# Block order, row-statistics matmul order, late modulation GEMM and output stores in the closing phase of the hybrid layer step

A Trainium2 kernel in Tile, reviewed for correctness before it was run.

## The reference

~~~python
import functools
import jax, jax.numpy as jnp
from jax import lax
import numpy as np
D_MODEL = 1024
BATCH = 1
SEQ = 1024
DEPTH = 1
DEC_BATCH = 8
DEC_SEQ = 4
PAST_LEN = 1024
PAGE_SIZE = 128
N_HEADS = 8
HEAD_DIM = 64
ATT_WIDTH = N_HEADS * HEAD_DIM
CONV_WIDTH = 512
CONV_K = 31
FFN_HIDDEN = -(-8 * D_MODEL // (3 * 256)) * 256
Q_BLOCK = 128
FORGET_BIAS = 7.0
EPS = 1e-6
NEG_INF = -1e30
Q_OFF = 0
K_OFF = Q_OFF + ATT_WIDTH
V_OFF = K_OFF + ATT_WIDTH
F_OFF = V_OFF + ATT_WIDTH
GLU_OFF = F_OFF + N_HEADS
GA_OFF = GLU_OFF + 2 * CONV_WIDTH
GB_OFF = GA_OFF + D_MODEL
N_IN = GB_OFF + D_MODEL
kernel_name = 'fox_conformer_gated_hybrid_step'
def _rmsnorm(x, g):
    xf = x.astype(jnp.float32)
    y = xf * lax.rsqrt(jnp.mean(xf * xf, axis=-1, keepdims=True) + EPS)
    return (y * g.astype(jnp.float32)).astype(x.dtype)
def _layernorm(x, g, b):
    xf = x.astype(jnp.float32)
    mu = jnp.mean(xf, axis=-1, keepdims=True)
    var = jnp.mean(jnp.square(xf - mu), axis=-1, keepdims=True)
    y = (xf - mu) * lax.rsqrt(var + EPS) * g.astype(jnp.float32) + b.astype(jnp.float32)
    return y.astype(x.dtype)
def _fox_prompt(q, k, v, logf):
    B, S = q.shape[0], q.shape[1]
    nb = S // Q_BLOCK
    scale = HEAD_DIM ** -0.5
    kf = k.astype(jnp.float32)
    vf = v.astype(jnp.float32)
    C = lax.cumsum(logf.astype(jnp.float32), axis=1)
    Ck = jnp.transpose(C, (0, 2, 1))
    qb = jnp.swapaxes(q.reshape(B, nb, Q_BLOCK, N_HEADS, HEAD_DIM), 0, 1)
    Cb = jnp.swapaxes(C.reshape(B, nb, Q_BLOCK, N_HEADS), 0, 1)
    kpos = jnp.arange(S)
    def one_block(args):
        qi, Ci, i = args
        s = jnp.einsum('bqhd,bkhd->bhqk', qi.astype(jnp.float32), kf) * scale
        s = s + jnp.transpose(Ci, (0, 2, 1))[..., None] - Ck[:, :, None, :]
        qpos = i * Q_BLOCK + jnp.arange(Q_BLOCK)
        s = jnp.where(kpos[None, :] <= qpos[:, None], s, NEG_INF)
        p = jax.nn.softmax(s, axis=-1)
        return jnp.einsum('bhqk,bkhd->bqhd', p, vf)
    o = lax.map(one_block, (qb, Cb, jnp.arange(nb)))
    return jnp.swapaxes(o, 0, 1).reshape(B, S, N_HEADS, HEAD_DIM).astype(q.dtype)
def _fox_sample(q, k, v, logf, k_past, v_past, logf_past):
    P = k_past.shape[1]
    T = q.shape[1]
    scale = HEAD_DIM ** -0.5
    qf = q.astype(jnp.float32)
    Cn = jnp.transpose(lax.cumsum(logf.astype(jnp.float32), axis=1), (0, 2, 1))
    R = lax.cumsum(logf_past.astype(jnp.float32), axis=1, reverse=True)
    R = jnp.concatenate([R[:, 1:], jnp.zeros_like(R[:, :1])], axis=1)
    R = jnp.transpose(R, (0, 2, 1))
    s_past = jnp.einsum('bthd,bshd->bhts', qf, k_past.astype(jnp.float32)) * scale
    s_past = s_past + Cn[..., None] + R[:, :, None, :]
    s_new = jnp.einsum('bthd,bshd->bhts', qf, k.astype(jnp.float32)) * scale
    s_new = s_new + Cn[..., None] - Cn[:, :, None, :]
    s_new = jnp.where(jnp.tril(jnp.ones((T, T), dtype=bool)), s_new, NEG_INF)
    p = jax.nn.softmax(jnp.concatenate([s_past, s_new], axis=-1), axis=-1)
    o = (jnp.einsum('bhts,bshd->bthd', p[..., :P], v_past.astype(jnp.float32))
         + jnp.einsum('bhts,bshd->bthd', p[..., P:], v.astype(jnp.float32)))
    return o.astype(q.dtype)
def _depthwise_causal_conv(u_pad, w, b):
    y = lax.conv_general_dilated(u_pad, w[:, None, :].astype(u_pad.dtype), window_strides=(1,),
                                 padding='VALID', dimension_numbers=('NWC', 'WIO', 'NWC'),
                                 feature_group_count=CONV_WIDTH)
    return y + b.astype(u_pad.dtype)
def _layer(x, c, lw, attend, conv_left):
    (rms1_g, rms2_g, w_ada, b_ada, w_in, b_in, dw_w, dw_b, ln_g, ln_b,
     w_pa, w_pb, b_pb, w_o, w_ffn_in, w_ffn_out) = lw
    B, L = x.shape[0], x.shape[1]
    mod = jax.nn.silu(c) @ w_ada + b_ada
    sh1, sc1, g1, sh2, sc2, g2 = jnp.split(mod, 6, axis=-1)
    h = _rmsnorm(x, rms1_g) * (1 + sc1[:, None, :]) + sh1[:, None, :]
    z = h @ w_in + b_in
    q = z[..., Q_OFF:K_OFF].reshape(B, L, N_HEADS, HEAD_DIM)
    k = z[..., K_OFF:V_OFF].reshape(B, L, N_HEADS, HEAD_DIM)
    v = z[..., V_OFF:F_OFF].reshape(B, L, N_HEADS, HEAD_DIM)
    logf = jax.nn.log_sigmoid(z[..., F_OFF:GLU_OFF].astype(jnp.float32))
    glu_a, glu_b = jnp.split(z[..., GLU_OFF:GA_OFF], 2, axis=-1)
    gate_a = jax.nn.sigmoid(z[..., GA_OFF:GB_OFF])
    gate_b = jax.nn.sigmoid(z[..., GB_OFF:N_IN])
    o = attend(q, k, v, logf)
    y_a = o.reshape(B, L, ATT_WIDTH) @ w_pa
    u = glu_a * jax.nn.sigmoid(glu_b)
    u_pad = jnp.concatenate([conv_left.astype(u.dtype), u], axis=1)
    y_b = _depthwise_causal_conv(u_pad, dw_w, dw_b)
    y_b = jax.nn.silu(_layernorm(y_b, ln_g, ln_b)) @ w_pb + b_pb
    m = gate_a * y_a + gate_b * y_b
    x = x + g1[:, None, :] * (m @ w_o)
    h2 = _rmsnorm(x, rms2_g) * (1 + sc2[:, None, :]) + sh2[:, None, :]
    f_gate, f_up = jnp.split(h2 @ w_ffn_in, 2, axis=-1)
    x = x + g2[:, None, :] * ((jax.nn.silu(f_gate) * f_up) @ w_ffn_out)
    return x, k, v, logf, u_pad[:, -(CONV_K - 1):]
def setup_inputs(seed: int = 0) -> dict:
    key = jax.random.key(seed)
    ks = jax.random.split(key, 32)
    f32 = jnp.float32
    n_pages = PAST_LEN // PAGE_SIZE
    n_used = DEC_BATCH * n_pages
    n_phys = n_used + (n_used + 3) // 4
    def nrm(k, shape, fan_in, gain=1.0):
        return jax.random.normal(k, shape, f32) * (gain * fan_in ** -0.5)
    def small(k, shape):
        return 0.02 * jax.random.normal(k, shape, f32)
    def gain(k, shape):
        return 1.0 + 0.1 * jax.random.normal(k, shape, f32)
    page_table = jax.random.permutation(ks[0], n_phys)[:n_used].reshape(DEC_BATCH, n_pages).astype(jnp.int32)
    b_in = small(ks[1], (DEPTH, N_IN)).at[:, F_OFF:GLU_OFF].add(FORGET_BIAS)
    return {
        'x_prompt': jax.random.normal(ks[2], (BATCH, SEQ, D_MODEL), f32),
        'x_sample': jax.random.normal(ks[3], (DEC_BATCH, DEC_SEQ, D_MODEL), f32),
        'c_prompt': jax.random.normal(ks[4], (BATCH, D_MODEL), f32),
        'c_sample': jax.random.normal(ks[5], (DEC_BATCH, D_MODEL), f32),
        'cache_k': jax.random.normal(ks[6], (DEPTH, n_phys, PAGE_SIZE, N_HEADS, HEAD_DIM), f32),
        'cache_v': jax.random.normal(ks[7], (DEPTH, n_phys, PAGE_SIZE, N_HEADS, HEAD_DIM), f32),
        'cache_logf': jax.nn.log_sigmoid(FORGET_BIAS + 0.5 * jax.random.normal(ks[8], (DEPTH, n_phys, PAGE_SIZE, N_HEADS), f32)),
        'state_conv': 0.5 * jax.random.normal(ks[9], (DEPTH, DEC_BATCH, CONV_K - 1, CONV_WIDTH), f32),
        'page_table': page_table,
        'rms1_g': gain(ks[10], (DEPTH, D_MODEL)),
        'rms2_g': gain(ks[11], (DEPTH, D_MODEL)),
        'w_ada': nrm(ks[12], (DEPTH, D_MODEL, 6 * D_MODEL), D_MODEL, 0.5),
        'b_ada': small(ks[13], (DEPTH, 6 * D_MODEL)),
        'w_in': nrm(ks[14], (DEPTH, D_MODEL, N_IN), D_MODEL),
        'b_in': b_in,
        'dw_w': nrm(ks[15], (DEPTH, CONV_K, CONV_WIDTH), CONV_K),
        'dw_b': small(ks[16], (DEPTH, CONV_WIDTH)),
        'ln_g': gain(ks[17], (DEPTH, CONV_WIDTH)),
        'ln_b': small(ks[18], (DEPTH, CONV_WIDTH)),
        'w_pa': nrm(ks[19], (DEPTH, ATT_WIDTH, D_MODEL), ATT_WIDTH),
        'w_pb': nrm(ks[20], (DEPTH, CONV_WIDTH, D_MODEL), CONV_WIDTH),
        'b_pb': small(ks[21], (DEPTH, D_MODEL)),
        'w_o': nrm(ks[22], (DEPTH, D_MODEL, D_MODEL), D_MODEL),
        'w_ffn_in': nrm(ks[23], (DEPTH, D_MODEL, 2 * FFN_HIDDEN), D_MODEL),
        'w_ffn_out': nrm(ks[24], (DEPTH, FFN_HIDDEN, D_MODEL), FFN_HIDDEN),
        'final_g': gain(ks[25], (D_MODEL,)),
    }
def reference(x_prompt, x_sample, c_prompt, c_sample, cache_k, cache_v, cache_logf, state_conv,
              page_table, rms1_g, rms2_g, w_ada, b_ada, w_in, b_in, dw_w, dw_b, ln_g, ln_b,
              w_pa, w_pb, b_pb, w_o, w_ffn_in, w_ffn_out, final_g):
    B, S = x_prompt.shape[0], x_prompt.shape[1]
    DB = x_sample.shape[0]
    n_pages = page_table.shape[1]
    P = n_pages * PAGE_SIZE
    xp, xs = x_prompt, x_sample
    kp_l, vp_l, lp_l, cp_l, ks_l, vs_l, ls_l, cs_l = [], [], [], [], [], [], [], []
    for l in range(DEPTH):
        lw = (rms1_g[l], rms2_g[l], w_ada[l], b_ada[l], w_in[l], b_in[l], dw_w[l], dw_b[l],
              ln_g[l], ln_b[l], w_pa[l], w_pb[l], b_pb[l], w_o[l], w_ffn_in[l], w_ffn_out[l])
        zero_left = jnp.zeros((B, CONV_K - 1, CONV_WIDTH), xp.dtype)
        xp, k_p, v_p, lf_p, c_p = _layer(xp, c_prompt, lw, _fox_prompt, zero_left)
        kp_l.append(k_p.reshape(B, S // PAGE_SIZE, PAGE_SIZE, N_HEADS, HEAD_DIM))
        vp_l.append(v_p.reshape(B, S // PAGE_SIZE, PAGE_SIZE, N_HEADS, HEAD_DIM))
        lp_l.append(lf_p.reshape(B, S // PAGE_SIZE, PAGE_SIZE, N_HEADS))
        cp_l.append(c_p)
        k_past = cache_k[l][page_table].reshape(DB, P, N_HEADS, HEAD_DIM)
        v_past = cache_v[l][page_table].reshape(DB, P, N_HEADS, HEAD_DIM)
        lf_past = cache_logf[l][page_table].reshape(DB, P, N_HEADS)
        attend_s = functools.partial(_fox_sample, k_past=k_past, v_past=v_past, logf_past=lf_past)
        xs, k_s, v_s, lf_s, c_s = _layer(xs, c_sample, lw, attend_s, state_conv[l])
        ks_l.append(k_s)
        vs_l.append(v_s)
        ls_l.append(lf_s)
        cs_l.append(c_s)
    y_prompt = _rmsnorm(xp, final_g)
    y_sample = _rmsnorm(xs, final_g)
    return (y_prompt, y_sample,
            jnp.stack(kp_l), jnp.stack(vp_l), jnp.stack(lp_l), jnp.stack(cp_l),
            jnp.stack(ks_l), jnp.stack(vs_l), jnp.stack(ls_l), jnp.stack(cs_l))
_drawn_inputs = setup_inputs
def setup_inputs(seed=0):
    import zlib
    import numpy as np
    out = dict(_drawn_inputs(seed))
    spreads = {}
    factors = {'cache_k': 6.342,
     'cache_v': 5.42,
     'cache_logf': 48.292,
     'dw_b': 8.0,
     'ln_g': 4.904,
     'ln_b': 30.589,
     'b_pb': 8.0}
    for name, (base, spread) in spreads.items():
        noise = np.random.default_rng([zlib.crc32(name.encode()), seed]).standard_normal(out[name].shape)
        drawn = base * np.exp(spread * noise) if base else spread * noise
        out[name] = __import__('jax').numpy.asarray(drawn.astype(out[name].dtype))
    for name, factor in factors.items():
        out[name] = (out[name] * factor).astype(out[name].dtype)
    return out
~~~

## The kernel before

This version passed the check below.

Parts that the change does not touch are left out, as marked.

~~~python
from contextlib import ExitStack, nullcontext
import numpy as np
import concourse.bass as bass
import concourse.tile as tile
from concourse import mybir
from concourse._compat import with_exitstack
F32 = mybir.dt.float32
F32R = mybir.dt.float32r
I32 = mybir.dt.int32
AF = mybir.ActivationFunctionType
OP = mybir.AluOpType
PSUM = bass.MemoryType.PSUM
DRAM = bass.MemoryType.DRAM
P = 128
D = 1024
NP = 1024
DB, DT = 8, 4
NS = DB * DT
T = NP + NS
H, HD = 8, 64
CW, KC = 512, 31
KL = KC - 1
FF = 2816
NPG = 8
NPHYS = 80
KD = D // P
HT = FF // P
EPS = 1e-6
NEG = -1e30
CH = ((0, 384), (384, 384), (768, 288))
HS = 264
SUP = 2 * HS
CW3 = T // 3
ENDS = ((0, 352), (352, 352), (704, 352))
NF = 4
NK = 2
NHB = 3
NR = 3
OW = 150
QB = 5
ON = 150
KS = 2
NHR = 8
HF = 2
UW = KL + NP + DB * (KL + DT)
V_RMS1, V_RMS2, V_FIN, V_BPB = 0, 8, 16, 24
V_DWB, V_LNG, V_LNB = 32, 36, 40
V_BQ, V_BK, V_BA, V_BB, V_BGA, V_BGB = 44, 48, 52, 56, 60, 68
V_ADA, V_DW = 76, 124
V_N = V_DW + 4 * KC
C_ID, C_ONE, C_MASK, C_SEL, C_BT, C_BSEL, C_TJ, C_HM, C_NM, C_BM, C_TR = (
    0, 128, 256, 384, 640, 672, 928, 932, 940, 944, 960)
C_N = 964
def _consts():
    c = np.zeros((P, C_N), np.float32)
    c[:, C_ID:C_ID + P] = np.eye(P)
    c[:, C_ONE:C_ONE + P] = 1.0
    i = np.arange(P)
    c[:, C_MASK:C_MASK + P] = np.where(i[None, :] > i[:, None], -NEG, 0.0)
    hp, bb, h2, t = i // 32, i // 8 % 4, i // 4 % 2, i % 4
    for g in range(2):
        b, h = 4 * g + bb, 2 * hp + h2
        c[b * 8 + h, C_SEL + g * P + i] = 1.0
        for j in range(4):
            c[b * 4 + j, C_BSEL + g * P + i] = 1.0
        c[i, C_BM + g * 8 + b] = 1.0
    r = np.arange(NS)
    c[:NS, C_BT:C_BT + NS] = (r[:, None] // 4 == r[None, :] // 4) & (r[:, None] <= r[None, :])
    c[r, C_TJ + r % 4] = 1.0
    c[i, C_HM + 2 * hp + h2] = 1.0
    c[:, C_NM:C_NM + 4] = np.where(np.arange(4)[None, :] > t[:, None], NEG, 0.0)
    c[i, C_TR + t] = 1.0
    return c
@with_exitstack
def hybrid_step(ctx, tc, xT, cT, vec, bvf, con, stT, ptab, ptabr, kcT, vc, lfc, w_ada, w_in, w_vfa, w_vfb,
# ... lines 76 to 78 left out
    def mkpool(**kw):
        return tc.alloc_tile_pool(reuse_waits="tile", **kw)
    cst = mkpool(name="cst", bufs=1)
    wp = mkpool(name="wp", bufs=1)
    ap = mkpool(name="ap", bufs=1, side="right")
    dram = ctx.enter_context(tc.tile_pool(name="dram", bufs=1, space=DRAM))
    psp = ctx.enter_context(tc.tile_pool(name="psp", bufs=1, space=PSUM))
    mm_tags = ["mm", "S"]
    def ps_mm():
        mm_tags.append(mm_tags.pop(0))
        return psp.tile([P, 512], F32, name="mm", tag=mm_tags[-1], bufs=2)
    def ps_s():
        return psp.tile([P, 512], F32, name="pss", tag="S", bufs=2)
    def ps_tr():
        return psp.tile([P, 512], F32, name="ptr", tag="tr", bufs=2)
    st_tags = ["st", "pv"]
    def ps_st():
        st_tags.append(st_tags.pop(0))
        return psp.tile([P, 512], F32, name="pst", tag=st_tags[-1], bufs=1)
    def ps_pv():
        return psp.tile([P, 512], F32, name="ppv", tag="pv", bufs=1)
    def ev(pool_, tag, bufs, shape=(P, 384)):
        return pool_.tile(list(shape), F32, name=tag, tag=tag, bufs=bufs)
    C = cst.tile([P, C_N], F32, name="con")
    V = cst.tile([P, V_N], F32, name="vec")
    cTt = cst.tile([P, KD, 32], F32, name="cT")
    mod = cst.tile([P, 48, 9], F32, name="mod")
    gP = cst.tile([P, 2, KD], F32, name="gP")
    gS = cst.tile([P, 2, KD, DB], F32, name="gS")
# ... lines 108 to 114 left out
    def load_x(c):
        o, n = CH[c]
        t = x0.tile([P, KD, n], F32, name=f"x{c}")
        in_order(sp.dma_start(t, xT[:, KD * o:KD * (o + n)].rearrange("p (k n) -> p k n", k=KD)))
        xt.append(t)
    act.activation(cTt, cTt, AF.Silu)
    wap = mkpool(name="wap", bufs=1, side="right")
    def ada(i, pl, tag, bufs, psum):
        ps = psum()
        for k in range(KD):
            w = pl.tile([P, KD, P], F32, name="wa", tag=tag, bufs=bufs).rearrange("p a b -> p (a b)")
            d = sp.dma_start(w, w_ada[k * P:(k + 1) * P, i * 1024:(i + 1) * 1024])
            if i < 2:
                in_order(d)
            for g in range(4):
                pe.matmul(ps[32 * g:32 * g + 32, :256], cTt[:, k, :], w[:, g * 256:(g + 1) * 256],
                          start=(k == 0), stop=(k == KD - 1))
        with tc.high_priority() if i < 2 else nullcontext():
            s = ev(wp, "gev", 4)
            d = act.copy(s[:, :256], ps[:, :256])
            if i == 1:
                in_order(d)
            pt = psum()
            for q in range(2):
                pe.transpose(pt[:, q * P:(q + 1) * P], s[:, q * P:(q + 1) * P], ident)
            src = pt[:, :256].rearrange("p (q g r) -> p g q r", q=2, g=4)[:, :, :, 0:9]
            b = V[:, V_ADA + i * 8:V_ADA + i * 8 + 8].rearrange("p (g q) -> p g q", g=4)
            dve.tensor_tensor(mod[:, i * 8:(i + 1) * 8, :].rearrange("p (g q) r -> p g q r", g=4),
                              src, b.unsqueeze(3).broadcast_to([P, 4, 2, 9]), OP.add)
            if i == 1:
                gains(0, V_RMS1, 8)
    def gains(i, vcol, sc):
        g = V[:, vcol:vcol + KD]
        dve.scalar_tensor_tensor(gP[:, i, :], mod[:, sc:sc + KD, 0], 1.0, g, op0=OP.add, op1=OP.mult)
        dve.scalar_tensor_tensor(gS[:, i, :, :], mod[:, sc:sc + KD, 1:9], 1.0,
                                 g.unsqueeze(2).broadcast_to([P, KD, DB]), op0=OP.add, op1=OP.mult)
    def rstd(s, n, denom):
        nb = -(-n // P)
        nf = n // P
        v = sm.tile([P, 5], F32, name="rv", tag="rv", bufs=2)
        if n % P:
            pool.memset(v, 1.0)
        ps = ps_st()
        s = s if isinstance(s, list) else [s]
        for b in range(nb):
            m = min(P, n - b * P)
            for i, part in enumerate(s):
                pe.matmul(ps[:m, b:b + 1], part[:, b * P:b * P + m], ones[:, 0:1], start=(i == 0),
                          stop=(i == len(s) - 1))
        dve.tensor_scalar(v[:, :nf], ps[:, :nf], 1.0 / denom, EPS, OP.mult, OP.add)
        if n % P:
            dve.tensor_scalar(v[:n % P, nf:nb], ps[:n % P, nf:nb], 1.0 / denom, EPS, OP.mult, OP.add)
        v = v[:, :nb]
        y = sm.tile([P, 5], F32, name="ry", tag="ry", bufs=2)[:, :nb]
        t = sm.tile([P, 5], F32, name="rt", tag="rt", bufs=2)[:, :nb]
        dve.tensor_scalar(t.bitcast(I32), v.bitcast(I32), 1, None, OP.logical_shift_right)
        dve.tensor_scalar(y.bitcast(I32), t.bitcast(I32), -1.0, float(0x5F3759DF), OP.mult, OP.add)
        for _ in range(3):
            dve.tensor_tensor(t, y, y, OP.mult)
            dve.scalar_tensor_tensor(t, t, -0.5, v, op0=OP.mult, op1=OP.mult)
            dve.scalar_tensor_tensor(y, t, 1.5, y, op0=OP.add, op1=OP.mult)
        dg = sm.tile([P, 400], F32, name="dg", tag="dg", bufs=1)
        prs = []
        for b in range(nb):
            m = min(P, n - b * P)
            if b % 4 == 0:
                prs.append(ps_st())
            d, to = b % 3 * P, b % 4 * P
            dve.tensor_scalar(dg[:m, d:d + m], ident[:m, :m], y[:m, b:b + 1], None, OP.mult)
            pe.matmul(prs[-1][:, to:to + m], ones[:m, :], dg[:m, d:d + m], start=True, stop=True)
        return prs if n > 512 else prs[0]
    def sumsq(tiles, n):
        s = sm.tile([P, 400], F32, name="ssum", tag="ssum", bufs=2)
        for i, t in enumerate(tiles):
            if i == 0:
                act.activation(s[:, :n], t, AF.Square)
            else:
                q = ev(sm, "sq", 2, (P, 400))
                act.activation(q[:, :n], t, AF.Square)
                dve.tensor_tensor(s[:, :n], s[:, :n], q[:, :n], OP.add)
        return s
    A = {}
    def act_tiles(c):
        n = CH[c][1] + 2 * (c == 2)
        return (ap.tile([P, KD, n], F32R, name=f"ah{c}", tag=f"ah{c}", bufs=1),
                ap.tile([P, KD, n], F32R, name=f"al{c}", tag=f"al{c}", bufs=1))
    def modulate(c, x, pr, i, sh, pl, eng, extra=False):
        o, n = CH[c]
        npr = min(n, NP - o)
        ah, al = A[c] = act_tiles(c)
        for k in range(KD):
# ... lines 206 to 254 left out
    def split_w(src, nk, eng=dve, pl=wp, tags=("wh", "wl"), bufs=2, q=sp, pinned=False):
        raw = wp.tile([P, KD, P], F32, name="wr", tag="wr", bufs=3)
        wh, wl = [pl.tile([P, KD * P], F32R, name=nm, tag=tg, bufs=bufs)[:, :KD * P].rearrange(
            "p (k n) -> p k n", n=P) for nm, tg in zip(("wh", "wl"), tags)]
        d = q.dma_start(raw[:, :nk, :], src.rearrange("p (k n) -> p k n", n=P))
        if pinned:
            in_order(d)
        step = 8 if pinned else nk
        for k in range(0, nk, step):
            r = slice(k, min(k + step, nk))
            d = act.copy(wh[:, r, :], raw[:, r, :])
            if pinned:
# ... lines 267 to 280 left out
    def gemm_a(w, c, ps=None):
        ps = ps_mm() if ps is None else ps
        ah, al = A[c]
        gemm(ps, w, lambda k: (ah[:, k, :CH[c][1]], al[:, k, :CH[c][1]]), KD, CH[c][1])
# ... lines 285 to 291 left out
    pr = rstd_x(0)
    ada(1, wap, "wa", 5, ps_tr)
    normalise(0, pr)
    first = []
# ... lines 296 to 305 left out
    load_x(2)
    ada(0, wap, "wa", 5, ps_tr)
    wap.release()
    in_order(sp.dma_start(C[:, C_MASK:], con[:, C_MASK:]))
    qp = None
    qkD = [[[dram.tile([P, NP], F32, name=f"qkD{p}{w}{r}") for r in range(2)] for w in range(2)] for p in range(4)]
    def qk_out(p, what, c, ps, b=None):
        o, n = CH[c]
        npr = min(n, NP - o)
        t = ev(wp, "gev", 4)
        hi = qp.tile([P, 384], F32R, name="qkh", tag="qkh", bufs=QB)
        lo = qp.tile([P, 384], F32R, name="qkl", tag="qkl", bufs=QB)
# ... lines 318 to 333 left out
    qs = cst.tile([P, 4, NS], F32, name="qs")
    ks = cst.tile([P, 4, NS], F32, name="ks")
    bqk = cst.tile([P, 2, 4], F32, name="bqk")
# ... lines 337 to 341 left out
    for c in range(2):
        for i, w in enumerate(first):
            ps = gemm_a(w, c)
            early[c, i] = ev(w0p, "early", 8)
# ... lines 346 to 351 left out
    for i, w in enumerate(first):
        ps = ps_mm()
        ah, al = A[2]
        n = CH[2][1]
        gemm(ps, w, lambda k: (ah[:, k, :], al[:, k, :]), KD, n + 2)
        p, what = divmod(i, 2)
        b = sm.tile([P, 1], F32, name="bsh", tag="bsh", bufs=4)
# ... lines 359 to 369 left out
    tabr = lfp.tile([DB * NPG, 1], I32, name="tabr")
    sp.dma_start(tabr, ptabr)
    Lg = lfp.tile([64, H * P], F32, name="Lg")
    pool.indirect_dma_start(out=Lg, out_offset=None, in_=lfc,
                            in_offset=bass.IndirectOffsetOnAxis(ap=tabr[:, :1], axis=0))
    lfD = dram.tile([DB, NPG, H, P], F32, name="lfD")
    act.dma_start(lfD.rearrange("b j h s -> (b j) (h s)"), Lg)
    RR = rrp.tile([64, NP + 1], F32, name="RR")
# ... lines 378 to 381 left out
    Vs = ap2.tile([NS, CW], F32, name="Vs")
    lgf = ap2.tile([P, 9, H], F32, name="lgf")
    fz = ap2.tile([P, 9, H], F32, name="fz")
    Cq = ap2.tile([P, 8, H], F32, name="Cq")
    acD = [dram.tile([P, T], F32, name=f"acD{ct}") for ct in range(4)]
    cvD = [dram.tile([P, T], F32, name=f"cvD{ct}") for ct in range(4)]
    oD = [dram.tile([P, T], F32, name=f"oD{p}") for p in range(4)]
    vD = [dram.tile([P, 8, 2, P], F32, name=f"vD{p}") for p in range(4)]
# ... lines 390 to 396 left out
    gD = [[dram.tile([P, T], F32, name=f"gD{w}_{j}") for j in range(KD)] for w in range(2)]
    def gate_steps(i, *wq):
        which, j = divmod(i, KD)
        w = w_in_tile(16 + i, *wq)
        for c in range(3):
            o, n = CH[c]
            ps = ps_mm()
            ah, al = A[c]
            for k in range(KD):
                mm3(ps, w, k, KD, ah[:, k, :n], al[:, k, :n], n)
                if k < KD - 1:
                    yield
            t = ev(wp, "gev", 4)
            vcol = (V_BGA, V_BGB)[which] + j
            act.activation(t[:, :n], ps[:, :n], AF.Identity, bias=V[:, vcol:vcol + 1])
# ... lines 412 to 416 left out
    def glu(ct):
        u = cvp.tile([P, UW], F32, name="u", tag="u", bufs=2)
# ... lines 419 to 430 left out
        for c in range(3):
            o, n = CH[c]
            npr = min(n, NP - o)
            ps = gemm_a(wa, c)
            ba = V[:, V_BA + ct:V_BA + ct + 1]
# ... lines 436 to 443 left out
        with tc.high_priority(offset=-3000):
            a = cvp.tile([P, T], F32, name="acc", tag="acc", bufs=2)
# ... lines 446 to 451 left out
            pr = cvp.tile([P, DB, KC], F32, name="cpr", tag="cpr", bufs=2)
# ... lines 453 to 458 left out
    vfb = big.tile([P, 520], F32, name="vfb", tag="mrow", bufs=1)
    sp.dma_start(vfb, bvf.broadcast_to([P, 520]))
    pool.memset(fz, 0.0)
    for half, (src, w0, nw) in enumerate(((w_vfa, 0, 256), (w_vfb, 256, 264))):
        raw = big.tile([P, KD, nw], F32, name="vr", tag="big", bufs=4)
        sp.dma_start(raw, src.rearrange("p (k n) -> p k n", k=KD))
        wh = big.tile([P, KD, nw], F32R, name="vh", tag="big", bufs=4)
        wl = big.tile([P, KD, nw], F32R, name="vl", tag="big", bufs=4)
# ... lines 467 to 471 left out
        for i in range(9):
            c, b = i // 3, i % 3
            m = P if i < 8 else NS
            ah, al = A[c]
            ps = ps_mm()
            for k in range(KD):
                th, tl = ah[:, k, b * P:b * P + m], al[:, k, b * P:b * P + m]
                pe.matmul(ps[:m, :nw], th, wh[:, k, :], start=(k == 0), stop=False)
                pe.matmul(ps[:m, :nw], th, wl[:, k, :], start=False, stop=False)
                pe.matmul(ps[:m, :nw], tl, wh[:, k, :], start=False, stop=(k == KD - 1))
            dst = ev(wp, "gev", 4)[:, :256] if i < 8 else Vs[:, w0:w0 + 256]
            dve.tensor_tensor(dst, ps[:m, :256], vfb[:m, w0:w0 + 256], OP.add)
            if i < 8:
                act.dma_start(vO[:, i * CW + w0:i * CW + w0 + 256], dst)
                vs_ = dst.rearrange("p (a h d) -> p a h d", a=2, h=2)
                vh = big.tile([P, 2, 2, P], F32R, name="vhl", tag="vhl", bufs=2)
# ... lines 488 to 496 left out
    e = sm.tile([P, 72], F32, name="lge")
    d = sm.tile([P, 72], F32, name="lgd")
    s2 = sm.tile([P, 72], F32, name="lgs")
    dve.scalar_tensor_tensor(e, fl, -1.0, fl, op0=OP.mult, op1=OP.min)
    act.activation(e, e, AF.Exp)
    dve.tensor_scalar(d, e, 2.0, None, OP.add)
# ... lines 503 to 508 left out
    dve.scalar_tensor_tensor(d, d, 1.0, e, op0=OP.add, op1=OP.mult)
    dve.tensor_scalar(lo, fl, 0.0, None, OP.min)
    dve.scalar_tensor_tensor(lo, d, -2.0, lo, op0=OP.mult, op1=OP.add)
    act.dma_start(lfO, lo)
    L = big.tile([64, NPG, P], F32, name="L", tag="big", bufs=4)
# ... lines 514 to 521 left out
    tab = dcp.tile([1, DB * NPG], I32, name="tab")
    sp.dma_start(tab, ptab)
    rows = dcp.tile([P, NP], F32, name="rows", tag="L", bufs=1)
# ... lines 525 to 529 left out
    crow = dcp.tile([P, NP + DT], F32, name="crow", tag="dt", bufs=1)[:, :NP]
    dve.tensor_tensor_scan(crow[:H, :], rows[:H, :], rows[:H, :], 0.0, OP.add, OP.bypass)
    cD = dram.tile([H, NP], F32, name="cD")
# ... lines 533 to 537 left out
    def load_page(eng, dst, src, b, j):
        i = b * NPG + NPG - 1 - j
        ins = nc.cur_bb.bb.instructions
        n0 = len(ins)
        r = eng.value_load(tab[0:1, i:i + 1], min_val=0, max_val=NPHYS - 1)
        eng.dma_start(dst, src[bass.ds(r, 1), :, :].rearrange("o p n -> (o p) n"))
        for x in nc.cur_bb.bb.instructions[n0:]:
            tc.stamp_issue_order_token(x, f"pages{eng is pool}")
    def load_k(b, half):
        t = dcp.tile([P, 4, 4, P], F32, name="kt", tag="kv", bufs=4)
# ... lines 548 to 550 left out
    def load_v(g, j):
        t = dcp.tile([P, 4, CW], F32, name="vt", tag="kv", bufs=4)
# ... lines 553 to 555 left out
    Q4 = dcp.tile([P, 2, 4, 4, 32], F32, name="Q4")
# ... lines 557 to 565 left out
    cn = dcp.tile([NS, H], F32, name="cn")
    dve.tensor_copy(cn, pc[:NS, :H])
    cx = dcp.tile([NS, DT, H], F32, name="cx")
    dve.tensor_tensor(cx, cn.unsqueeze(1).broadcast_to([NS, DT, H]),
                      C[:NS, C_TJ:C_TJ + 4].unsqueeze(2).broadcast_to([NS, DT, H]), OP.mult)
    def decode_group(g):
# ... lines 572 to 574 left out
        w4 = dcp.tile([P, DT, H], F32, name="w4", tag="w4", bufs=1)
        dve.tensor_tensor(w4, pc[:, :DT * H].rearrange("p (t h) -> p t h", h=H),
                          C[:, C_HM:C_HM + H].unsqueeze(1).broadcast_to([P, DT, H]), OP.mult)
        cn4 = dcp.tile([P, DT], F32, name="cn4", tag="cn4", bufs=1)
        dve.tensor_reduce(cn4, w4, mybir.AxisListType.X, OP.add)
        ct = dcp.tile([P, 2 * DT], F32, name="ct", tag="ct", bufs=1)
        dve.tensor_tensor(ct[:, :DT], cn4, C[:, C_TR:C_TR + 4], OP.mult)
        cr = sm.tile([P, 4], F32, name="cr", tag="st", bufs=6)
# ... lines 583 to 587 left out
        for half in range(2):
            pe.matmul(pss[half], sel, RR[:, half * 512:half * 512 + 512], start=True, stop=False,
                      skip_group_check=True)
        for bb in range(4):
            b = 4 * g + bb
            for half in range(2):
                kt = load_k(b, half)
                for hp in range(4):
                    pe.matmul(pss[half][32 * hp:32 * hp + 32, :], Q4[:, g, hp, bb, :],
                              kt[:, :, hp, :], start=False, stop=(bb == 3),
                              skip_group_check=True)
            for hp in range(4):
                pe.matmul(psn[32 * hp:32 * hp + 32, 0:DT], Q4[:, g, hp, bb, :], ks[:, hp, b * DT:(b + 1) * DT],
                          start=(bb == 0), stop=(bb == 3))
        t = dcp.tile([P, NP + DT], F32, name="dt", tag="dt", bufs=1)
# ... lines 603 to 612 left out
        pT = dcp.tile([P, NPG, P], F32, name="pT", tag="L", bufs=1)
# ... lines 614 to 620 left out
        pn = dcp.tile([P, DB, DT], F32, name="pn", tag="pn", bufs=1)
# ... lines 622 to 625 left out
        pTn = dcp.tile([NS, P], F32, name="pTn", tag="pTn", bufs=1)
# ... lines 627 to 636 left out
        od = dcp.tile([P, CW], F32, name="od", tag="dt", bufs=1)
# ... lines 638 to 641 left out
        os_ = dcp.tile([P, 4, 4, DT], F32, name="os", tag="os", bufs=1)
# ... lines 643 to 661 left out
    def conv_ln(c):
# ... lines 663 to 668 left out
        s = sm.tile([P, 400], F32, name="lnsum", tag="ssum", bufs=2)
# ... lines 670 to 686 left out
    identr = ap2.tile([P, P], F32R, name="identr")
    maskr = ap2.tile([P, P], F32R, name="maskr")
# ... lines 689 to 692 left out
    def ptile(c2):
        if c2 > 1:
            return atp.tile([P, NP], F32, name="px", tag="px", bufs=4)
        return atp.tile([P, 512], F32, name="py", tag="py", bufs=4)
    def softmax_rows(h, i, t, ck, q, k, kl):
        n = P * (i + 1)
        m = sm.tile([P, 4], F32, name="mx", tag="mx", bufs=6)
        prev = 3e38
        qb = slice(i * P, (i + 1) * P)
        for nm, s0 in enumerate(range(0, n, 512)):
            w = min(512, n - s0)
            ps = ps_s()
            pe.matmul(ps[:, :w], q[:, qb], k[:, s0:s0 + w], start=True, stop=False)
# ... lines 706 to 708 left out
            dve.tensor_tensor_reduce(out=t[:, s0:s0 + w], in0=ps[:, :w], in1=ck[:, s0:s0 + w], scale=1.0, scalar=prev,
                                     op0=OP.add, op1=OP.min, accum_out=m[:, nm:nm + 1])
            prev = m[:, nm:nm + 1]
        cq = Cq[:, i, h:h + 1]
        st = sm.tile([P, 4], F32, name="st", tag="st", bufs=6)
# ... lines 714 to 722 left out
    def load_head(h):
# ... lines 724 to 726 left out
        def head_tile(name, dt=F32R):
            return atl.tile([P, NP], dt, name=name, tag=f"{name}{h2}", bufs=1)
# ... lines 729 to 741 left out
    def weighted(h, c2, pr):
# ... lines 743 to 745 left out
        def turn(kb2):
            pt = ps_tr()
            th = atp.tile([P, 512], F32R, name="pth", tag="pth", bufs=3)
            tl = atp.tile([P, 512], F32R, name="ptl", tag="ptl", bufs=3)
            slots = [(0, 0, 0), (0, 1, P)] + ([(1, 1, 2 * P)] if kb2 == c2 else [(1, 0, 2 * P), (1, 1, 3 * P)])
            for kb, i, off in slots:
                kk = (2 * kb2 + kb) * P
                pe.transpose(pt[:, off:off + P], pr[i][:, kk:kk + P], ident)
            w = P * len(slots)
            act.copy(th[:, :w], pt[:, :w])
            dve.tensor_tensor(tl[:, :w], pt[:, :w], th[:, :w].bitcast(F32), OP.subtract)
            return th, tl
        def times_v(kb2, th, tl):
            last = kb2 == c2
            for kb in range(2):
                lhs = vh[:, 2 * kb2 + kb, :]
                cols = slice(P, 256) if last and kb else slice(0, 256)
                src = slice(256, 256 + (cols.stop - cols.start)) if kb else slice(0, 256)
                pe.matmul(po[:, cols], lhs, th[:, src], start=(kb2 == 0 and kb == 0), stop=False)
                pe.matmul(po[:, cols], lhs, tl[:, src], start=False, stop=(last and kb == 1))
        held = []
        for kb2 in range(c2 + 1):
            held.append((kb2, *turn(kb2)))
            if len(held) > 1:
                times_v(*held.pop(0))
        times_v(*held[0])
        half = ev(atp, "half", 1, (64, 256))
        ot = ev(atp, "ot", 2, (64, 256))
        act.copy(half, po[64:128, :256])
        dve.tensor_tensor(ot, po[0:64, :256], half, OP.add)
        act.dma_start(oD[p][64 * h2:64 * h2 + 64, c2 * 256:(c2 + 1) * 256], ot)
    units = [(h, c2) for h in range(H) for c2 in (3, 1, 2, 0)]
    ready = []
    load_head(0)
    load_head(1)
    for n, u in enumerate(units):
        ready.append((*u, scores(*u)))
        if n in (0, 8, 16):
            conv_ln(n // 8)
        if len(ready) > 2:
            weighted(*ready.pop(0))
        if n % 4 == 1 and 4 < n < 28:
            load_head(n // 4 + 1)
    for x in ready:
        weighted(*x)
    for i in (9, 8, 6, 5, 4, 3, 2, 1, 0):
        gate(i, dve, sp)
        if 3 <= i < 7:
            ada(8 - i, wp, "wr", 3, ps_mm)
    gains(1, V_RMS2, 32)
    atl.release()
    atp.release()
    ap2.release()
    mm_tags += ["S", "tr"]
    st_tags.append("pv")
    lt = mkpool(name="lt", bufs=1)
    XA, XB = [lt.tile([P, KD // 2, T], F32, name=nm, tag=nm, bufs=1) for nm in ("XA", "XB")]
    xD = dram.tile([P, KD, T], F32, name="xD")
    def X(j):
        return (XA, XB)[j // 4][:, j % 4, :]
    ykp = mkpool(name="ykp", bufs=1)
    def split_act(src):
        r = []
        for k in range(4):
            raw = ykp.tile([P, T], F32, name="yr", tag="yr", bufs=2)
            sp.dma_start(raw, src[k])
            hi = ykp.tile([P, T], F32R, name="yh", tag="yh", bufs=5)
            lo = ykp.tile([P, T], F32R, name="yl", tag="yl", bufs=5)
            act.copy(hi, raw)
            dve.tensor_tensor(lo, raw, hi.bitcast(F32), OP.subtract)
            r.append((hi, lo))
        return r
    def branch(which, src, w_p, width, out):
        xs = split_act(src)
        for j in range(KD):
            w = split_ahead(w_p[j], 4)
            for o in range(0, T, width):
                zg = ev(wp, "gev", 4)[:, :width]
                sp.dma_start(zg, gD[which][j][:, o:o + width])
                act.activation(zg, zg, AF.Sigmoid)
                ps = ps_mm()
                gemm(ps, w, lambda k: (xs[k][0][:, o:o + width], xs[k][1][:, o:o + width]), 4, width)
                out(j, o, ps[:, :width], zg)
    def out_b(j, o, ps, zg):
        dve.scalar_tensor_tensor(X(j)[:, o:o + CW3], ps, V[:, V_BPB + j:V_BPB + j + 1], zg,
                                 op0=OP.add, op1=OP.mult)
    def out_a(j, o, ps, zg):
        h, l = [merged(o // SUP, r, j)[:, o % SUP:o % SUP + HS] for r in range(2)]
        dve.tensor_tensor(zg, ps, zg, OP.mult)
# ... lines 835 to 841 left out
    def bp_tile(i, dt=F32R):
        return bp.tile([P, T], dt, name="b", tag=f"b{i}", bufs=1)
# ... lines 844 to 851 left out
    R = uq.tile([P, T], F32, name="R")
    def half_factors(q, new):
# ... lines 854 to 861 left out
        def modulated(i, half):
            u = ev(uq, "u", 4, (P, 4, HS))
            at = o + half * HS
            n = min(HS, NP - at)
            for k in range(4):
                kk = 4 * i + k
# ... lines 868 to 899 left out
    def residual(dst, ps, j, o, n, md, src):
        npr = min(n, NP - o)
        dve.scalar_tensor_tensor(dst[:, :npr], ps[:, :npr], mod[:, md + j, 0:1], src[:, :npr],
                                 op0=OP.mult, op1=OP.add)
        if n > npr:
            t = sm.tile([P, NS], F32, name="rs", tag="rs", bufs=2)
# ... lines 906 to 916 left out
    for q in range(2):
        o = SUP * q
        s = ev(lt2, "s1", 1, (P, SUP))
        for j in range(KD):
            where = () if q == 0 and j < 2 else (lt2, ("wh3", "wl3"), 2)
            w = split_ahead(w_o[j], KD, dve, *where)
            xr = ev(lt2, "xr", 2, (P, SUP))
            for ch, (co, cn) in enumerate(CH):
                lo, hi = max(o, co), min(o + SUP, co + cn)
                if lo < hi:
                    at = KD * co + j * cn - co
                    sp.dma_start(xr[:, lo - o:hi - o], xT[:, at + lo:at + hi])
            pss = [ps_mm() for _ in range(2)]
            for k in range(KD):
                for i, ps in enumerate(pss):
                    mm3(ps, w, k, KD, *[merged(q, r, k)[:, i * HS:(i + 1) * HS] for r in range(2)], HS)
            xj = X(j)[:, o:o + SUP]
            with tc.high_priority() if j == KD - 1 else nullcontext():
                for i, ps in enumerate(pss):
                    part = slice(i * HS, (i + 1) * HS)
                    residual(xj[:, part], ps, j, o + i * HS, HS, 16, xr[:, part])
                sq_add(s, j == 0, xj, SUP, ev(lt2, "s2", 2, (P, SUP)) if j else None)
            sp.dma_start(xD[:, j, o:o + SUP], xj)
        with tc.high_priority():
            prs = rstd(s, SUP, D)
        for i, pr in enumerate(prs):
            n = min(512, SUP - 512 * i)
            act.copy(R[:, o + 512 * i:o + 512 * i + n], pr[:, :n])
        if q == 0:
            B = [half_factors(0, lambda: by_four([bp_tile(i) for i in range(14)]))]
# ... lines 947 to 949 left out
    hD = [dram.tile([P, T], F32, name=f"hD{t}") for t in range(HT)]
    wtags = ["wh", "wl"] * 2 + [14, 15]
    rtags = ["wr", "wr", "wr", "wr2"][:NR]
    def w_tile():
        wtags.append(wtags.pop(0))
# ... lines 955 to 957 left out
        else:
            pl, bufs = (fb, 4) if tag == "w2" else (wp, 2)
            w = pl.tile([P, KD * P], F32R, name="wc", tag=tag, bufs=bufs)
        return w.rearrange("p (s n) -> p s n", s=2)
    def raw_tile(src, n):
        rtags.append(rtags.pop(0))
        pl, bufs = (wp, 3) if rtags[-1] == "wr" else (fb or fa, 1)
        raw = pl.tile([P, KD, P], F32, name="wr", tag=rtags[-1], bufs=bufs).rearrange("p k n -> p (k n)")
        sp.dma_start(raw[:, :n], src)
# ... lines 967 to 992 left out
    def hidden(t, halves):
        with tc.high_priority(offset=OW if len(halves) == 2 else ON):
            w = pair_weights(t)
        for q in halves:
            hidden_half(t, q, w)
    def hidden_half(t, q, w):
        h = ev(fa, "h", NHB, (P, SUP))
        pa, pb, pc = [ps_mm() for _ in range(3)]
        def product(ps, i, new):
            x = B[q][i]
            for k in range(4):
                for j, (r, s) in enumerate(((0, 0), (0, 1), (1, 0))):
                    pe.matmul(ps[:, :HS], w[i][:, r, k * P:(k + 1) * P], x[s][:, k, :],
                              start=(new and k == 0 and j == 0), stop=(k == 3 and j == 2), skip_group_check=not new)
        def kept(ps):
            t = ev(wp, "gev", 4)[:, :HS]
            act.copy(t, ps[:, :HS])
            return t
        product(pa, 0, True)
        p1 = kept(pa)
        do_later()
        product(pb, 1, True)
        dve.tensor_tensor(p1, p1, pb[:, :HS], OP.add)
        act.activation(p1, p1, AF.Silu)
        product(pc, 2, True)
        p5 = kept(pc)
        product(pa, 3, False)
        u2 = kept(pa)
        product(pc, 4, False)
        dve.tensor_tensor(u2, u2, pc[:, :HS], OP.add)
        act.activation(u2, u2, AF.Silu)
        product(pa, 5, False)
        dve.tensor_tensor(p5, p5, pa[:, :HS], OP.add)
        dve.tensor_tensor(h[:, HS:], u2, p5, OP.mult)
        def end():
            product(pa, 6, False)
            dve.tensor_tensor(h[:, :HS], p1, pa[:, :HS], OP.mult)
            act.dma_start(hD[t][:, q * SUP:(q + 1) * SUP], h)
        later.append(end)
    for t in range(NF):
        hidden(t, (0,))
        if t == HF:
            B.append(half_factors(1, lambda: by_four(
                [x[:, i, :] for x in [lt.tile([P, 4, T], F32R, name="c", tag=tag, bufs=1) for tag in ("XA", "XB")] for i in range(4)] +
                [fa.tile([P, T], F32R, name="c", tag=f"c{i}", bufs=1) for i in range(6)])))
    for t in range(NF, NF + NK):
        hidden(t, (0, 1))
    uq.release()
    fb = mkpool(name="fb", bufs=1)
    wtags = ["wh", "wl"] * 2 + ["w2"] * 4
    rtags = ["wr", "wr", "wr", "wr2"]
    for t in range(NF + NK, HT):
        hidden(t, (0, 1))
    bp.release()
    h0 = mkpool(name="h0", bufs=1, side="right")
    def split_tiles(x, raw):
        act.copy(x[:, 0, :], raw)
        dve.tensor_tensor(x[:, 1, :], raw, x[:, 0, :].bitcast(F32), OP.subtract)
        return x[:, 0, :], x[:, 1, :]
    def load_hidden(e, pl, tags):
        o, n = ENDS[e]
        r = []
        for t in range(HT):
            raw = ev(*tags[t % len(tags)])[:, :n]
            sp.dma_start(raw, hD[t][:, o:o + n])
            r.append(split_tiles(pl.tile([P, 2, n], F32R, name="f", tag=f"f{t}", bufs=1), raw))
        return r
    hidden(0, (1,))
    hidden(1, (1,))
    ff = {0: load_hidden(0, h0, [(sm, "sq", 2, (P, 400)), (sm, "ssum", 2, (P, 400))])}
    for t in range(2, NF):
        hidden(t, (1,))
    do_later()
    fb.release()
    fa.release()
    lt.release()
    op = mkpool(name="op", bufs=1)
    gev = (wp, "gev", 4, (P, 384))
    Y, sums, done, late = {}, {}, {}, {}
    def out(j, blocks):
        for e in blocks:
            if e not in Y:
                Y[e] = op.tile([P, KD, ENDS[e][1]], F32, name="Y", tag=f"Y{e % 2}", bufs=1)
        ps = {e: ps_mm() for e in blocks}
        for k0 in range(0, HT, 4):
            nk = min(4, HT - k0)
            with tc.high_priority():
                if k0 % 8 == 0:
                    nr = min(KD, HT - k0) * P
                    raw = wp.tile([P, KD, P], F32, name="wr", tag="wr", bufs=3).rearrange("p k n -> p (k n)")
                    sp.dma_start(raw[:, :nr], w_fo[j][:, k0 * P:k0 * P + nr])
                wtags.append(wtags.pop(0))
                w = wp.tile([P, 2, 4 * P], F32R, name="wo", tag=wtags[-1], bufs=2)[:, :, :nk * P]
                w = split_tiles(w, raw[:, k0 % 8 * P:(k0 % 8 + nk) * P])
            for e in blocks:
                n = ENDS[e][1]
                for k in range(nk):
                    f = ff[e][k0 + k]
                    for i, (r, x) in enumerate(((0, 0), (0, 1), (1, 0))):
                        pe.matmul(ps[e][:, :n], w[r][:, k * P:(k + 1) * P], f[x], start=(k0 + k + i == 0),
                                  stop=(k0 + k == HT - 1 and i == 2))
        for e in blocks:
            o, n = ENDS[e]
            x = ev(*gev)[:, :n]
            sp.dma_start(x, xD[:, j, o:o + n])
            y = Y[e][:, j, :]
            residual(y, ps[e], j, o, n, 40, x)
            done[e] = done.get(e, 0) + 1
            if done[e] < KD:
                if done[e] == 1:
                    sums[e] = sm.tile([P, 400], F32, name="s2", tag="ssum", bufs=2)
                sq_add(sums[e], done[e] == 1, y, n)
                act.activation(y, y, AF.Copy, scale=V[:, V_FIN + j:V_FIN + j + 1])
            else:
                q = ev(sm, "sq", 2, (P, 400))
                act.activation(q[:, :n], y, AF.Square)
                sums[e] = [sums[e], q]
                late[e] = j
    def final(e):
        o, n = ENDS[e]
        pr = rstd(sums[e], n, D)
        y = Y[e][:, late[e], :]
        act.activation(y, y, AF.Copy, scale=V[:, V_FIN + late[e]:V_FIN + late[e] + 1])
        yc = yT[:, KD * o:KD * (o + n)].rearrange("p (k n) -> p k n", k=KD)
        step = 2 if e == 2 else 4
        for j0 in range(0, KD, step):
            for j in range(j0, j0 + step):
                y = Y[e][:, j, :]
                dve.tensor_tensor(y, y, pr[:, :n], OP.mult)
            (act if j0 // step % 2 else sp).dma_start(yc[:, j0:j0 + step, :], Y[e][:, j0:j0 + step, :])
    wtags = ["wh", "wl"]
    h1 = mkpool(name="h1", bufs=1)
    hr = mkpool(name="hr", bufs=1)
    hraw = [(hr, "hr", NHR, (P, 352))]
    out(0, (0,))
    ff[1] = load_hidden(1, h1, hraw)
    out(1, (0,))
    for j in range(2, KD):
        out(j, (0, 1))
    out(0, (1,))
    final(0)
    ff[2] = load_hidden(2, h0, hraw)
    out(1, (1,))
    final(1)
    for j in range(KD):
        out(j, (2,))
    final(2)
    hr.release()
    h1.release()
    op.release()
    sm.release()
    h0.release()
    wp.release()
    cst.release()
def _tiles(w, cols=P):
    k, n = w.shape
    return np.ascontiguousarray(w.reshape(k // P, P, n // cols, cols).transpose(2, 1, 0, 3)).reshape(
        n // cols, P, -1)
def _cols(v):
    return v.reshape(-1, P).T
def _layout(i):
    x = np.concatenate([i["x_prompt"].reshape(NP, D), i["x_sample"].reshape(NS, D)])
    xk = x.T.reshape(KD, P, T)
    xT = np.concatenate([xk[:, :, o:o + n].transpose(1, 0, 2).reshape(P, -1) for o, n in CH], 1)
    c = np.concatenate([i["c_prompt"], i["c_sample"], np.zeros((23, D), np.float32)])
    w_in, b_in = i["w_in"][0], i["b_in"][0]
    vec = np.concatenate(
        [_cols(v) for v in (i["rms1_g"][0], i["rms2_g"][0], i["final_g"], i["b_pb"][0], i["dw_b"][0], i["ln_g"][0],
                            i["ln_b"][0], b_in[:1024], b_in[1544:], i["b_ada"][0])] +
        [i["dw_w"][0].T.reshape(4, P, KC).transpose(1, 0, 2).reshape(P, -1)], 1)
    kc = i["cache_k"][0].reshape(NPHYS, P, 4, P)[:, ::-1]
# ... lines 1164 to 1176 left out
_OUTS = dict(yT=(P, KD * T), kT=(4, P, T), vO=(P, 8 * CW), vsO=(NS, CW), lfO=(P, 9 * H),
             ucp=(4, P, KL), ucs=(4, P, DB * KL))
def _unlayout(r):
    y = np.empty((D, T), np.float32)
    for o, n in ENDS:
        y[:, o:o + n] = r["yT"][:, KD * o:KD * (o + n)].reshape(P, KD, n).transpose(1, 0, 2).reshape(D, n)
    y = y.T
# ... lines 1184 to 1193 left out
def kernel(**inputs):
# ... lines 1195 to 1198 left out
    aps = {n: nc.dram_tensor(n, a.shape, mybir.dt.from_np(a.dtype), kind="ExternalInput").ap()
           for n, a in arrays.items()}
    for n, shape in _OUTS.items():
        aps[n] = nc.dram_tensor(n, shape, F32, kind="ExternalOutput").ap()
# ... lines 1203 to 1207 left out
~~~

## The change

The change shortens the tail of the kernel. The final output blocks are reordered so that the block holding the sample rows is no longer last. In `rstd`, all column sums of the first partial are issued before those of the second, so most of the reduction can run before the last tile's squares are ready. The last modulation slice, `ada(5)`, moves out of the gate phase into the hidden loop, since only the output residual needs it. The last block's stores are cut into finer pieces so that the first store leaves sooner.

~~~diff
--- before.py
+++ after.py
@@ -30,9 +30,9 @@
 CH = ((0, 384), (384, 384), (768, 288))
 HS = 264
 SUP = 2 * HS
 CW3 = T // 3
-ENDS = ((0, 352), (352, 352), (704, 352))
+ENDS = ((0, 352), (704, 352), (352, 352))
 NF = 4
 NK = 2
 NHB = 3
 NR = 3
@@ -155,13 +155,13 @@
         if n % P:
             pool.memset(v, 1.0)
         ps = ps_st()
         s = s if isinstance(s, list) else [s]
-        for b in range(nb):
-            m = min(P, n - b * P)
-            for i, part in enumerate(s):
+        for i, part in enumerate(s):
+            for b in range(nb):
+                m = min(P, n - b * P)
                 pe.matmul(ps[:m, b:b + 1], part[:, b * P:b * P + m], ones[:, 0:1], start=(i == 0),
-                          stop=(i == len(s) - 1))
+                          stop=(i == len(s) - 1), skip_group_check=len(s) > 1)
         dve.tensor_scalar(v[:, :nf], ps[:, :nf], 1.0 / denom, EPS, OP.mult, OP.add)
         if n % P:
             dve.tensor_scalar(v[:n % P, nf:nb], ps[:n % P, nf:nb], 1.0 / denom, EPS, OP.mult, OP.add)
         v = v[:, :nb]
@@ -789,9 +789,9 @@
     for x in ready:
         weighted(*x)
     for i in (9, 8, 6, 5, 4, 3, 2, 1, 0):
         gate(i, dve, sp)
-        if 3 <= i < 7:
+        if 4 <= i < 7:
             ada(8 - i, wp, "wr", 3, ps_mm)
     gains(1, V_RMS2, 32)
     atl.release()
     atp.release()
@@ -1042,8 +1042,10 @@
     wtags = ["wh", "wl"] * 2 + ["w2"] * 4
     rtags = ["wr", "wr", "wr", "wr2"]
     for t in range(NF + NK, HT):
         hidden(t, (0, 1))
+        if t == NF + NK + 2:
+            ada(5, wp, "wr", 3, ps_mm)
     bp.release()
     h0 = mkpool(name="h0", bufs=1, side="right")
     def split_tiles(x, raw):
         act.copy(x[:, 0, :], raw)
@@ -1113,14 +1115,14 @@
         pr = rstd(sums[e], n, D)
         y = Y[e][:, late[e], :]
         act.activation(y, y, AF.Copy, scale=V[:, V_FIN + late[e]:V_FIN + late[e] + 1])
         yc = yT[:, KD * o:KD * (o + n)].rearrange("p (k n) -> p k n", k=KD)
-        step = 2 if e == 2 else 4
-        for j0 in range(0, KD, step):
-            for j in range(j0, j0 + step):
+        cuts = (0, 1, 2, 4, 6, 8) if e == 2 else (0, 4, 8)
+        for i, (j0, j1) in enumerate(zip(cuts, cuts[1:])):
+            for j in range(j0, j1):
                 y = Y[e][:, j, :]
                 dve.tensor_tensor(y, y, pr[:, :n], OP.mult)
-            (act if j0 // step % 2 else sp).dma_start(yc[:, j0:j0 + step, :], Y[e][:, j0:j0 + step, :])
+            (act if i % 2 else sp).dma_start(yc[:, j0:j1, :], Y[e][:, j0:j1, :])
     wtags = ["wh", "wl"]
     h1 = mkpool(name="h1", bufs=1)
     hr = mkpool(name="hr", bufs=1)
     hraw = [(hr, "hr", NHR, (P, 352))]
~~~

## The check

The check is the build for the chip, then a run in the instruction-level simulator with its race detector on. The run must end, and the outputs must be finite and agree with the reference within bounds. The ways it can end:

A. it passes
B. a data race: two accesses to the same memory (SBUF, PSUM or DRAM) that nothing orders, a PSUM bank conflict among them
C. a semaphore race: a wait that different increments can meet, or an increment or clear that is not ordered with a wait and can change what the wait sees
D. deadlock or hang: instructions wait on each other for ever, whether the build finds the cycle, the simulator stops, or the run times out
E. NaN or inf turns up in an output or on the way
F. wrong values: finite, but they differ from the reference by more than the check allows
G. a read of memory that was never written or still holds another tile's data, or an access out of bounds
H. the build refuses the kernel: no space, an operand or instruction that the hardware rules do not allow, or a check of the builder such as low-precision accumulation
I. the chip stops the program with an error

## The review, before the run

**`rstd` with two partials (least trust).** `final(e)` calls `rstd(sums[e], n, D)` with `sums[e] = [sums[e], q]`, so `len(s) == 2`, n = 352, nb = 3 and m = 128, 128, 96. All three sums go to columns 0, 1 and 2 of one `ps_st()` bank. The old loop finished each column before starting the next. The new order opens all three columns first, still with `start=(i == 0)`:

- i=0, b=0: start, writes column 0 on partitions 0–127.
- i=0, b=1: start, clears the bank's written-bits on all four quadrants, then writes column 1. Column 0's bit is now clear.
- i=0, b=2: start with m=96, clears quadrants 0–2, then writes column 2. Column 1's bit is now clear on partitions 0–95 and still set on 96–127.
- i=1, b=0: no start, bit clear everywhere, so it overwrites instead of adding.
- i=1, b=1: overwrites on partitions 0–95, adds on 96–127.
- i=1, b=2: adds correctly.

The Trainium skill's page "PSUM — Partial Sum Buffer" states this rule. A start matmul clears bits over the whole 2 KiB bank in the quadrants it writes, and two groups open in one bank and quadrant cannot both start. No hardware error follows. The group check would guard this, but `skip_group_check=len(s) > 1` turns it off exactly when there are two partials.

Rows 0–223 of each 352-row block therefore keep only `q`, the squares of one of eight channel tiles (j=7 for e=0 and e=2, j=1 for e=1). The variance is about 1/8 of the true one, so `rstd` is about 2.8 times too large. Tokens 0–223, 352–575 and 704–927 of `y_prompt` are scaled wrongly. Sample rows are rows 320–351 of block e=1, hence column 2, and stay right. Every value is finite and every column is written, so neither NaN nor an unwritten read appears. PE program order and the tracked read of `ps` leave no race. For the two-partial call `start=(i == 0 and b == 0)` would have been sound: the first matmul covers all four quadrants and later columns find clear bits.

**`rstd` with one partial.** Each matmul is its own start/stop group, in the same order as before. Safe.

**`ada(5)` in the hidden loop.** It fills `mod[:, 40:48]`. The visible reader is `residual(y, ps[e], j, o, n, 40, x)` in `out`, which comes later. `gains(1, V_RMS2, 32)` needs only `ada(4)`, still issued at i=4. `cTt`, `V`, `mod` and `ident` live in `cst`, which is released last.

**Slots for `ada(5)`.** Its eight weight tiles share tag `"wr"` (3 buffers, same shape) with the raw weights. Each is freed by its four matmuls, which depend only on `cTt` and their own PSUM tile. The held `pa` of the deferred `end` keeps one bank. Tags mm, S and tr give six slots, and the other tiles of the earlier half are released without waiting for `end`. In `gev` (4 slots), the deferred `p1`, ada's `s` and the next `p1` fit, because `p5` and `u2` are freed once `h` is written. No cycle found.

**`ENDS` order.** `load_hidden`, `out`, `final` and `_unlayout` all take (o, n) from `ENDS`. Every block is 352 wide, so tile shapes and `Y{e % 2}` are unchanged. Block 704 gives npr=320 and takes the sample branch in `residual` by offset. `ff[0]` still reads 0–351, inside the first half, and the other two blocks load after the last `do_later()`.

**Stores.** `cuts` (0,1,2,4,6,8) and (0,4,8) cover all eight tiles once. Each piece is multiplied before its DMA, and `late[e]` is scaled before the loop. Safe.

**Uninitialised reads.** `v` is memset when `n % P` is nonzero, and column 2 is read only on 96 partitions. Safe.

Chances: A 7%, B 1%, C 1%, D 3%, E 1%, F 83%, G 1%, H 3%, I 0%.

Forecast: F

## The result

The version gave wrong values.

~~~text
output 0 (1, 1024, 1024): relative error 1.528e+00 (under 2e-2 is asked for); farthest at (0, 181, 318): 19.31290626525879 for 6.288963317871094
output 1 (8, 4, 1024): relative error 1.156e-06 (under 2e-2 is asked for); farthest at (7, 1, 444): 2.0530097484588623 for 2.0529985427856445
output 2 (1, 1, 8, 128, 8, 64): relative error 4.349e-07 (under 2e-2 is asked for); farthest at (0, 0, 4, 44, 1, 12): 3.626512289047241 for 3.626509428024292
output 3 (1, 1, 8, 128, 8, 64): relative error 4.271e-07 (under 2e-2 is asked for); farthest at (0, 0, 7, 23, 2, 40): -0.8201311826705933 for -0.8201281428337097
output 4 (1, 1, 8, 128, 8): relative error 3.542e-06 (under 2e-2 is asked for); farthest at (0, 0, 3, 40, 1): -0.018255988135933876 for -0.018256179988384247
output 5 (1, 1, 30, 512): relative error 5.269e-07 (under 2e-2 is asked for); farthest at (0, 0, 8, 102): -2.0367190837860107 for -2.036715507507324
output 6 (1, 8, 4, 8, 64): relative error 4.940e-07 (under 2e-2 is asked for); farthest at (0, 0, 1, 6, 33): 2.799262762069702 for 2.7992658615112305
output 7 (1, 8, 4, 8, 64): relative error 4.919e-07 (under 2e-2 is asked for); farthest at (0, 0, 1, 3, 23): -2.871771812438965 for -2.871774911880493
output 8 (1, 8, 4, 8): relative error 4.185e-06 (under 2e-2 is asked for); farthest at (0, 1, 3, 1): -0.01825444959104061 for -0.018254609778523445
output 9 (1, 8, 30, 512): relative error 2.466e-07 (under 2e-2 is asked for); farthest at (0, 3, 29, 207): -1.6211023330688477 for -1.621105432510376
~~~

## Why

The fault is the new loop nest in `rstd`: `for i, part in enumerate(s):` outside `for b in range(nb):`, with `start=(i == 0)` left as it was. `final` calls it with `sums[e] = [sums[e], q]`, so there are two partials. With n = 352 there are three columns, of 128, 128 and 96 rows, all in one bank from `ps_st()`.

A start matmul clears the written-bits of the whole bank over the quadrants it writes. It does not clear only its own column. The order of events is:

1. i=0, b=0 starts and writes column 0.
2. i=0, b=1 starts, clears column 0's bits in all four quadrants, and writes column 1.
3. i=0, b=2 starts with m=96, clears column 1's bits on partitions 0–95, and writes column 2.
4. i=1, b=0 and b=1 do not start. Where they find clear bits they overwrite the first partial instead of adding to it.
5. i=1, b=2 finds its bits set and adds correctly.

The spoiled rows keep only `q`, the squares of one channel tile out of eight. The other seven, held in `sums[e]`, are lost. With equal tiles the scale would come out √8 ≈ 2.83 times too large.

The report agrees. The farthest element is token 181, which is block 0, column 1, partition 53. There 19.3129 / 6.28896 ≈ 3.07, which means `q` held about 1/9.4 of that row's sum.

By the quadrant count, 224 rows of each block are wrong, 672 prompt tokens in all. If the relative error is a ratio of norms, a common factor 2.83 gives about 1.83 · √(672/1024) ≈ 1.48, against the reported 1.528.

Output 1 is right at 1.156e-06. Its 32 rows are rows 320–351 of the block at 704, so they lie in column 2, the column opened last. That fits this fault. Alone it does not exclude a fault that touches prompt rows only, since `residual` treats prompt and sample rows in separate branches; the size of the error and the code point to `rstd`.

`skip_group_check=len(s) > 1` does not cause the arithmetic. It switches off the group check for exactly these matmuls. Whether that check would have refused the new order was not run.

By reading, the `ENDS` order, the moved `ada(5)` and the `cuts` have no part in the reported error. Output 1 passes through the block now at index 1, the late modulation slice and the stores cut at (0, 4, 8), and it agrees. The finer `cuts` serve only the block at 352, which holds no sample rows; by the code they cover all eight tiles once.

No repair is shown. One way is to restore the old nest, `b` outside and `i` inside, in which each column is finished before the next opens. The earlier version passed with it; with the other edits it is not run.

To keep the new order, `start=(i == 0 and (b == 0 or len(s) == 1))` should cure the fault. The first matmul has m=128 and clears all four quadrants, the other columns of the first partial then find clear bits and overwrite, and the second partial adds. This is not run.

The report does not settle whether tokens 224–255 and their counterparts in the other blocks (column 1, partitions 96–127) came out right. Clearing by quadrant spares them; clearing the bank on all partitions would not. Both fit 1.528.

## On a chip

Yes. By the Trainium skill's page "PSUM — Partial Sum Buffer", trn2 clears the bits over the bank and the written quadrants and raises no error, so a chip would return finite, wrongly scaled prompt rows. This rests on that page and the code; no chip run is shown.

## The review in hindsight

The review was right. The deciding step was to list the six matmuls of the two-partial call in issue order and mark the state of each column's bits after every start. It took the bank over the written quadrants as the unit cleared, and so found that only the last column accumulates on all its rows.

Its prediction that `y_prompt` would be scaled by about 2.8 while the sample rows stayed right matches the report: 3.07 at token 181, and output 1 at 1.156e-06.

One sentence went beyond the evidence. "The group check would guard this" is stated as fact, but nothing printed shows what that check refuses. The code shows only that `skip_group_check` is now set when there are two partials.

Its exact list of wrong tokens also depends on quadrant-wise clearing, which the report does not confirm for column 1's last 32 partitions.

## What to carry to other kernels

When loops around accumulating matmuls are interchanged, list the matmuls per PSUM bank in issue order and follow the written-bits. A start clears the written-bits of every column of the bank in the quadrants it writes, so check that no start falls between the first and the last matmul of another group in the same bank and quadrant. Look hardest where a change also adds a flag that skips a check on those same matmuls. An error that spares the column opened last is a sign of this fault.
